# A change to a kernel

A Trainium2 kernel in raw Bass. Each change is traced through the code before it is run; then its result is given, and at the end why.

## The inputs

From the reference program:

~~~python
D_MODEL = 1024
BATCH = 1
SEQ = 256
DEPTH = 2
DEC_BATCH = 8
DEC_SEQ = 4
PAST_LEN = 2048
PAGE_SIZE = 128
SSD_HEAD_DIM = 64
SSD_INNER = D_MODEL
SSD_HEADS = SSD_INNER // SSD_HEAD_DIM
SSD_GROUPS = 2
SSD_HPG = SSD_HEADS // SSD_GROUPS
SSD_STATE = 128
SSD_CONV = 4
SSD_CHUNK = 128
SSD_CONV_DIM = SSD_INNER + 2 * SSD_GROUPS * SSD_STATE
SSD_IN = SSD_INNER + SSD_CONV_DIM + SSD_HEADS
RWKV_HEAD_DIM = 64
RWKV_DIM = D_MODEL
RWKV_HEADS = RWKV_DIM // RWKV_HEAD_DIM
RWKV_DECAY_LORA = 64
RWKV_A_LORA = 64
RWKV_GATE_LORA = 128
RWKV_IN = 3 * RWKV_DIM + RWKV_DECAY_LORA + RWKV_A_LORA + RWKV_GATE_LORA
RWKV_LN_EPS = 64e-5
MLA_HEADS = 8
MLA_NOPE = 128
MLA_ROPE = 64
MLA_QK = MLA_NOPE + MLA_ROPE
MLA_V = 128
MLA_Q_RANK = 512
MLA_KV_RANK = 256
MLA_IN = MLA_Q_RANK + MLA_KV_RANK + MLA_ROPE
MLA_OUT = MLA_HEADS * MLA_V
ROPE_BASE = 10000.0
Q_BLOCK = 128
IN_DIM = SSD_IN + RWKV_IN + MLA_IN
N_BRANCH = 3
D_FF = 2816
FFN_CONV = 3
NORM_EPS = 1e-6
~~~

The reference program's inputs, by name, type and shape:

~~~text
x_prompt: float32 [1, 256, 1024]
x_sample: float32 [8, 4, 1024]
cache_kv_latent: float32 [2, 160, 128, 256]
cache_k_rope: float32 [2, 160, 128, 64]
page_table: int32 [8, 16]
state_ssm: float32 [2, 8, 16, 64, 128]
state_ssm_conv: float32 [2, 8, 3, 1536]
state_rwkv: float32 [2, 8, 16, 64, 64]
state_rwkv_shift: float32 [2, 8, 3328]
state_ffn_conv: float32 [2, 8, 2, 5632]
norm_mix_g: float32 [2, 1024]
w_in: float32 [2, 1024, 6736]
ssd_conv_w: float32 [2, 4, 1536]
ssd_conv_b: float32 [2, 1536]
ssd_dt_bias: float32 [2, 16]
ssd_a_log: float32 [2, 16]
ssd_d: float32 [2, 16]
ssd_norm_g: float32 [2, 1024]
rwkv_shift_mu: float32 [2, 3328]
rwkv_w0: float32 [2, 1024]
rwkv_w_up: float32 [2, 64, 1024]
rwkv_a0: float32 [2, 1024]
rwkv_a_up: float32 [2, 64, 1024]
rwkv_g_up: float32 [2, 128, 1024]
rwkv_k_k: float32 [2, 1024]
rwkv_k_a: float32 [2, 1024]
rwkv_r_k: float32 [2, 16, 64]
rwkv_ln_g: float32 [2, 1024]
rwkv_ln_b: float32 [2, 1024]
mla_q_a_g: float32 [2, 512]
mla_w_q_b: float32 [2, 512, 8, 192]
mla_kv_a_g: float32 [2, 256]
mla_w_kb: float32 [2, 256, 8, 128]
mla_w_vb: float32 [2, 256, 8, 128]
mla_q_norm_g: float32 [2, 192]
mla_k_norm_g: float32 [2, 192]
w_gate: float32 [2, 1024, 3072]
b_gate: float32 [2, 3072]
w_o_ssd: float32 [2, 1024, 1024]
w_o_rwkv: float32 [2, 1024, 1024]
w_o_mla: float32 [2, 1024, 1024]
w_out: float32 [2, 1024, 1024]
norm_ffn_g: float32 [2, 1024]
ffn_w_up: float32 [2, 1024, 5632]
ffn_conv_w: float32 [2, 3, 5632]
ffn_conv_b: float32 [2, 5632]
ffn_w_down: float32 [2, 2816, 1024]
~~~

## The kernel

This version passes the check below. Parts that the changes do not touch are left out, as marked.

~~~python
from contextlib import ExitStack
import numpy as np
import concourse.bass as bass
from concourse import mybir
F32 = mybir.dt.float32
I32 = mybir.dt.int32
F32R = mybir.dt.float32r
ALU = mybir.AluOpType
ACT = mybir.ActivationFunctionType
AX = mybir.AxisListType
ds = bass.ds
P = 128
D = 1024
DT = D // P
SEQ = 256
# ... lines 16 to 18 left out
NSAM = NB * NS
T = SEQ + NSAM
# ... lines 21 to 27 left out
RWKV_IN = 3 * D + 256
RT = RWKV_IN // P
# ... lines 30 to 38 left out
CH = 64
RING = 3
BANK = 512
# ... lines 42 to 69 left out
        at, n = CCOL[name]
# ... lines 71 to 95 left out
    for n, (first, rows) in enumerate(TOK):
# ... lines 97 to 111 left out
    def __init__(self, eng, sem, base=0):
        self.eng, self.sem, self.base, self.n = eng, sem, base, 0
# ... lines 114 to 120 left out
    def col(self, name, j=0, n=None, rows=P):
        at, width = CCOL[name]
        return self.const[0:rows, at + j:at + (width if n is None else j + n)]
    def par(self, name, j=0, n=1):
        at, width = PCOL[name]
# ... lines 126 to 143 left out
    def sem(self, name):
        s = self.nc.alloc_semaphore(name + self.tag)
        self.sems.append(s)
        return s
    def sb(self, name, shape, dt=F32):
        return self.ctx.enter_context(self.nc.sbuf_tensor(name + self.tag, shape, dt))
# ... lines 150 to 174 left out
        banks = st.ps("x_banks", [P, 8, BANK])
# ... lines 176 to 201 left out
    at = (turn * RING + slot) * width + first_col
    sp.dma_start(ring[:, slot, :].rearrange("p (t n) -> p t n", n=width),
                 w[:, ds(at, width)].rearrange("(t p) n -> p t n", p=P)).then_inc(loaded[slot], 16)
def round_unit(nc, act, ring, heads, loaded, multiplied, rounded, turn, slot, first, per=16, tiles=DT * 2):
# ... lines 206 to 209 left out
def rest_unit(ops, eng, ring, heads, rests, rounded, split, turn, slot, tiles=DT * 2):
# ... lines 211 to 226 left out
        row = ds(page, 1)
# ... lines 228 to 232 left out
def mla_project(nc, k):
    w = k.ldram("w_in")
    with Stage(nc) as st:
# ... lines 236 to 246 left out
        banks = st.ps("mla_banks", [P, 8, BANK])
# ... lines 248 to 254 left out
        made, kept, squared = st.sem("products_made"), st.sem("products_kept"), st.sem("squared")
# ... lines 256 to 258 left out
        with st.block() as block:
# ... lines 260 to 315 left out
            def _(act):
# ... lines 317 to 337 left out
                for i in range(6):
# ... lines 339 to 341 left out
                    dst = k.cqT[:, i, :] if i < 4 else k.ckvT[:, i - 4, :]
# ... lines 343 to 400 left out
def mla_qkv(nc, k):
    with Stage(nc) as st:
# ... lines 403 to 409 left out
        banks = st.ps("qkv_banks", [P, 8, BANK])
# ... lines 411 to 415 left out
        turned, t_kept = st.sem("bank_turned"), st.sem("bank_kept")
# ... lines 417 to 430 left out
        with st.block() as block:
# ... lines 432 to 521 left out
            def _(act):
# ... lines 523 to 557 left out
                def turned_out(n):
                    first, rows = TOK[n]
                    for g, (what, part, half) in enumerate(GROUPS):
# ... lines 561 to 563 left out
                        if what == "q":
                            dst = (k.qnT, k.qrT)[part][0:r, 4 * half:4 * half + 4, first:first + rows]
# ... lines 566 to 628 left out
def mla_prompt(nc, k):
    with Stage(nc) as st:
# ... lines 631 to 633 left out
        rows = st.sb("sample_rows", [P, 6, DT, 32])
        banks = st.ps("attn_banks", [P, 8, BANK])
# ... lines 636 to 642 left out
        normed, turned, t_kept, out, o_kept, step = (st.sem(n) for n in ("probs_normed", "probs_turned", "probs_T_ready", "head_made", "head_kept", "dve_step"))
# ... lines 644 to 787 left out
def mla_absorb(nc, k):
    with Stage(nc) as st:
# ... lines 790 to 793 left out
        mask = st.sb("new_mask", [NSAM, NSAM])
        banks = st.ps("absorb_banks", [P, 8, BANK])
        turned, t_kept, made, qa_kept = st.sem("kb_turned"), st.sem("kb_T_kept"), st.sem("qa_made"), st.sem("qa_kept")
# ... lines 797 to 882 left out
def rwkv_sample_pool(nc, k, pool, step):
    c = Chain(pool, step)
    R, W, K, V, KK, KKA = range(6)
# ... lines 886 to 896 left out
        rows = slice(v0, v0 + VQ)
        S, tmp = k.state[:, rows, :], k.state_tmp[:, :, :]
# ... lines 899 to 909 left out
def cache_attention(nc, k):
# ... lines 911 to 922 left out
    with Stage(nc) as st:
# ... lines 924 to 927 left out
        sums = st.sb("latent_sums", [P, LW])
# ... lines 929 to 955 left out
        turned, headed, t_kept, keyed, scored, squared, summed, taken = (st.sem(n) for n in (
# ... lines 957 to 979 left out
        with st.block() as block:
# ... lines 981 to 1024 left out
            def _(pe):
# ... lines 1026 to 1046 left out
                def finish(b, slot, at):
# ... lines 1048 to 1058 left out
                    if at in VALUES:
# ... lines 1060 to 1063 left out
                        for j in range(*VALUES[at]):
                            g = j % 4
                            c = lat[:, slot, j, :] if j < PAGES else new_c1[:, :]
                            last = nc.tensor.matmul(mbank[32 * g:32 * g + 32, 0:LW], s[:, slot, j, :], c, start=j < 4, stop=j + 4 >= J,
                                                    skip_group_check=True)
# ... lines 1069 to 1216 left out
def ssd_project(nc, k):
    G, NZ, NX, NU = 2, 4, 6, 10
    ORDER = [NZ, NZ + 1, 0, NZ + 2, NZ + 3, 1, NZ + 4, NZ + 5, 2, 3, NU]
    AT = [ORDER.index(NZ + x) for x in range(NX)]
    W = 3 + SEQ + NB * (3 + NS)
    w = k.ldram("w_in")
    with Stage(nc) as st:
# ... lines 1224 to 1228 left out
        rows = st.sb("conv_last_rows", [3 + 3 * NB, SSD_CONV_DIM])
# ... lines 1230 to 1234 left out
        banks = st.ps("ssd_banks", [P, 8, BANK])
# ... lines 1236 to 1241 left out
        made, freed, step = (st.sem(n) for n in ("unit_made", "unit_evacuated", "dve_step"))
        vmade, v_kept = st.sem("latent_values_made"), st.sem("latent_values_kept")
        convolved, act_done, kept = (st.sem(n) for n in ("tile_convolved", "tile_activated", "last_kept"))
        turned, rows_kept, stored, dt_made = (st.sem(n) for n in ("rows_turned", "rows_kept", "rows_stored", "dt_made"))
# ... lines 1246 to 1248 left out
        with st.block() as block:
# ... lines 1250 to 1355 left out
            def _(dve):
# ... lines 1357 to 1380 left out
                def convolve(x):
# ... lines 1382 to 1384 left out
                    for j in range(4):
                        for g in range(G):
                            tap = k.par("ssd_conv_w", j * CT + t0 + g)
                            dst, src = acc[:, r, g, 0:W - 3], raw[:, r, g, j:j + W - 3]
# ... lines 1389 to 1412 left out
def merge(nc, k):
    N = 3 * DT
    NU = N + DT // 2
    wg = k.ldram("w_gate")
    with Stage(nc) as st:
# ... lines 1418 to 1422 left out
        banks = st.ps("merge_banks", [P, 8, BANK])
        loaded = [st.sem(f"weights_loaded{r}") for r in range(RING)]
        rounded, split, out_rounded, out_split = (st.sem(n) for n in ("weights_rounded", "weights_split", "outputs_rounded", "outputs_split"))
        made, gated, joined, step = (st.sem(n) for n in ("unit_made", "gate_ready", "unit_joined", "dve_step"))
# ... lines 1427 to 1436 left out
        SPLIT_AT = {2: 1, DT + 1: 2}
        with st.block() as block:
            @block.sync
            def _(sp):
                for u in range(NU):
# ... lines 1442 to 1444 left out
                    for g in range(2):
                        if u < N:
                            br, d = u // DT, u % DT
# ... lines 1448 to 1460 left out
            def _(pe):
# ... lines 1462 to 1466 left out
                for u in range(NU):
                    r, br = u % RING, u // DT
# ... lines 1469 to 1491 left out
            def _(act):
# ... lines 1493 to 1509 left out
                for u in range(N):
                    if u in SPLIT_AT:
                        br = SPLIT_AT[u]
# ... lines 1513 to 1531 left out
            def _(dve):
# ... lines 1533 to 1552 left out
                for u in range(N):
                    d = u % DT
                    if u in SPLIT_AT:
                        br = SPLIT_AT[u]
# ... lines 1557 to 1576 left out
def ffn(nc, k):
    W = 2 + SEQ + NB * (2 + NS)
    HT, ND = FT // 2, 2 * DT
    wu = k.ldram("ffn_w_up")
    with Stage(nc) as st:
# ... lines 1582 to 1591 left out
        rows = st.sb("conv_last_rows", [2 + 2 * NB, 3, BANK])
        banks = st.ps("ffn_banks", [P, 8, BANK])
        loaded = [st.sem(f"weights_loaded{r}") for r in range(RING)]
        rounded, split, act_rounded, act_split = (st.sem(n) for n in ("weights_rounded", "weights_split", "product_rounded", "product_split"))
        made, freed, convolved, silu_done, unit_done = (st.sem(n) for n in ("unit_made", "unit_evacuated", "unit_convolved", "silu_ready", "unit_done"))
        step, kept, turned, rows_kept = (st.sem(n) for n in ("dve_step", "pads_zero", "rows_turned", "rows_kept"))
# ... lines 1598 to 1787 left out
def store_x(nc, k):
    with Stage(nc) as st:
        x_tm = st.sb("x_tm", [P, 3, D])
        banks = st.ps("x_banks", [P, 6, BANK])
        turned, kept, stored = st.sem("x_turned"), st.sem("x_rows_ready"), st.sem("x_stored")
        with st.block() as block:
            @block.tensor
            def _(pe):
                for n, (first, rows) in enumerate(TOK):
                    for d in range(DT):
                        last = nc.tensor.transpose(banks[0:rows, 2 * n + d // 4, d % 4 * P:(d % 4 + 1) * P], k.xT[:, d, first:first + rows], k.col("ident"))
                    last.then_inc(turned, 1)
            @block.vector
            def _(dve):
                for n, (first, rows) in enumerate(TOK):
                    dve.wait_ge(turned, n + 1)
# ... lines 1804 to 1816 left out
        last = nc.tensor.matmul(total, k.col("ones"), sq[:, d, :], start=d == 0, stop=d == DT - 1, skip_group_check=True)
    last.then_inc(summed, 1)
def norm_inverse(nc, k, act, total, inv, summed, inverse):
    act.wait_ge(summed, 1)
    nc.scalar.activation(inv, total, ACT.Ln, bias=k.col("eps"), scale=1.0 / D).then_inc(inverse, 1)
# ... lines 1822 to 1835 left out
def rwkv_enter(nc, k):
# ... lines 1837 to 1848 left out
    KK = {10: 0, 12: 1, 16: 2, 19: 3}
# ... lines 1850 to 1857 left out
    with Stage(nc) as st:
# ... lines 1859 to 1873 left out
        rows = early[:, RWKV_IN + SSD_CONV_DIM:RWKV_IN + SSD_CONV_DIM + 4 * P].rearrange("p (t n) -> p t n", n=P)
        fconv_rows = k.fT[0:NB * 2, :, :].rearrange("p a b -> p (a b)")[:, 0:2 * D_FF]
        banks = st.ps("u_banks", [P, 8, BANK])
# ... lines 1877 to 1886 left out
        turned, rows_out, stored = st.sem("last_transposed"), st.sem("last_rows_ready"), st.sem("last_stored")
# ... lines 1888 to 1891 left out
        cum_ready, before, to_end, e_before, e_end, samples_kept = (st.sem(n) for n in (
            "decay_sums_ready", "sum_before_ready", "sum_to_end_ready", "exp_before", "exp_to_end", "kk_samples_kept"))
# ... lines 1894 to 1917 left out
        def two(buf, p, cols=slice(None)):
            return buf[:, 2 * p:2 * p + 2, cols]
        prompt = slice(0, SEQ)
        with st.block() as block:
# ... lines 1922 to 1953 left out
            def _(pe):
                def multiply(s):
                    r = s % RING
                    pe.wait_ge(split, s + 1)
                    if s >= 2:
                        pe.wait_ge(mixed, s - 1)
                    for t in range(DT):
                        if s == 0:
                            pe.wait_ge(rested, t + 1)
                        c = slice(t * P, (t + 1) * P)
                        last = product(nc, banks[:, s % 2, 0:T], heads[:, r, c], rests[:, r, c],
                                       k.hh[:, t, :], k.hl[:, t, :], t == 0, t == DT - 1)
                    last.then_inc(multiplied, 1)
# ... lines 1967 to 1981 left out
                def lora_g(d):
# ... lines 1983 to 1987 left out
                    nc.tensor.matmul(banks[:, 3 + 2 * (d % 2), 0:T], g_up[:, d * P:(d + 1) * P], k.fT[:, 25, :], start=True, stop=True).then_inc(g_made, 1)
# ... lines 1989 to 1998 left out
                def turn_last(first, n):
# ... lines 2000 to 2009 left out
                    last.then_inc(turned, 1)
# ... lines 2011 to 2052 left out
            def _(act):
# ... lines 2054 to 2059 left out
                def evacuate(s):
# ... lines 2061 to 2068 left out
                    nc.scalar.activation(k.fT[:, tile, :], banks[:, s % 2, 0:T], ACT.Copy, scale=keep_mu[:, tile:tile + 1]).then_inc(evacuated, 1)
                def sigmoids(d):
# ... lines 2071 to 2074 left out
                    nc.scalar.activation(k.aT[:, d, :], banks[:, 4 + d % 2, 0:T], ACT.Sigmoid, bias=k.par("rwkv_a0", d)).then_inc(a_sig, 1)
# ... lines 2076 to 2085 left out
                def root_logs(half):
                    four = E[:, 4 * half:4 * half + 4, :]
                    act.wait_ge(kk_cut, 4 * half + 4)
                    nc.scalar.activation(four, four, ACT.Ln).then_inc(root_log, 1)
# ... lines 2090 to 2093 left out
                def exps(p):
                    act.wait_ge(before, p + 1)
                    nc.scalar.activation(two(k.alphaT, p), two(k.alphaT, p), ACT.Exp, scale=-C).then_inc(e_before, 1)
                    act.wait_ge(to_end, p + 1)
                    nc.scalar.activation(two(k.kendT, p), two(k.kendT, p), ACT.Exp, scale=-C).then_inc(e_end, 1)
# ... lines 2099 to 2109 left out
                def grow(p):
                    act.wait_ge(alpha_ready, p + 1)
                    nc.scalar.copy(k.samT[:, 4, 2 * p:2 * p + 2, :], two(E, p, slice(SEQ, T))).then_inc(samples_kept, 1)
                    nc.scalar.activation(two(E, p, prompt), two(k.betaT, p), ACT.Exp, scale=C).then_inc(e_neg, 1)
                    act.wait_ge(e_neg, p + 1)
                    nc.scalar.activation(two(k.betaT, p), two(k.betaT, p), ACT.Exp, scale=-C).then_inc(e_cum, 1)
                def keep_last(first, n):
                    done = list(LAST.values()).index((first, n))
                    act.wait_ge(turned, done + 1)
# ... lines 2119 to 2124 left out
                for buf, name in ((k.dt_bias, "ssd_dt_bias"), (k.a_log, "ssd_a_log"), (k.ssd_d, "ssd_d"),
                                  (k.q_gain, "mla_q_norm_g"), (k.k_gain, "mla_k_norm_g")):
                    act.dma_start(buf[:, :], k.d[name][ds(k.layer, 1), :].to_broadcast([P, buf.shape[1]])).then_inc(small_in, 16)
                for s in range(N):
                    if s + 2 < N:
                        round_weights(s + 2)
                    if s == 1:
                        act.wait_ge(mixed, 1)
                        act.wait_ge(lo_zero, 2)
                        nc.scalar.activation(lo[0:64, 0, :], k.fT[0:64, 24, :], ACT.Tanh).then_inc(lo_ready, 1)
                        nc.scalar.copy(lo[64:128, 1, :], k.fT[64:128, 24, :]).then_inc(lo_ready, 1)
                    if s == 2:
                        act.wait_ge(mixed, 2)
                        nc.scalar.activation(k.fT[:, 25, :], k.fT[:, 25, :], ACT.Sigmoid).then_inc(lo_ready, 1)
# ... lines 2139 to 2172 left out
            def _(dve):
# ... lines 2174 to 2189 left out
                def scan(p):
                    dve.wait_ge(w_sig, 2 * p + 2)
                    for d in (2 * p, 2 * p + 1):
                        last = nc.vector.tensor_tensor_scan(k.betaT[:, d, :], k.col("keep"), k.alphaT[:, d, :], 0.0, ALU.mult, ALU.add)
                    last.then_inc(cum_ready, 1)
                    dve.wait_ge(cum_ready, p + 1)
                    nc.vector.tensor_tensor(two(k.alphaT, p), two(k.betaT, p), two(k.alphaT, p), ALU.subtract).then_inc(before, 1)
# ... lines 2197 to 2210 left out
                def turn_kk(p):
                    dve.wait_ge(kk_ready, p + 1)
                    dve.wait_ge(a_sig, 2 * p + 2)
                    nc.vector.tensor_tensor(two(k.aT, p), two(k.aT, p), two(E, p), ALU.mult).then_inc(b_ready, 1)
                    dve.wait_ge(e_before, p + 1)
                    nc.vector.scalar_tensor_tensor(two(k.alphaT, p), two(E, p, prompt), -1.0, two(k.alphaT, p), ALU.mult, ALU.mult).then_inc(alpha_ready, 1)
                def rk(p):
# ... lines 2218 to 2225 left out
                    nc.vector.tensor_tensor(two(r_f, p, prompt), two(r_f, p, prompt), two(k.betaT, p), ALU.mult).then_inc(rho_ready, 1)
                def beta(p):
                    dve.wait_ge(rho_ready, p + 1)
                    dve.wait_ge(e_neg, p + 1)
                    nc.vector.tensor_tensor(two(k.betaT, p), two(k.aT, p, prompt), two(E, p, prompt), ALU.mult).then_inc(beta_ready, 1)
                    dve.wait_ge(e_end, p + 1)
                    dve.wait_ge(beta_ready, p + 1)
                    nc.vector.tensor_tensor(two(k.aT, p, prompt), two(k.aT, p, prompt), two(k.kendT, p), ALU.mult).then_inc(bend_ready, 1)
                def kend(p):
                    dve.wait_ge(bend_ready, p + 1)
                    nc.vector.tensor_tensor(two(k.kendT, p), two(k_f, p, prompt), two(k.kendT, p), ALU.mult).then_inc(kend_ready, 1)
# ... lines 2237 to 2249 left out
                nc.vector.tensor_scalar(keep_mu[:, :], k.par("rwkv_shift_mu", 0, RT), -1.0, 1.0, ALU.mult, ALU.add).then_inc(kept_ready, 1)
# ... lines 2251 to 2259 left out
                for s in range(N):
                    if s + 2 < N:
                        weight_rest(s + 2)
                    if s == 0:
                        dve.wait_ge(s_turned, 1)
                        nc.vector.tensor_copy(k.shift_T[:, :, :], turn_shift.rearrange("p (t n) -> p t n", t=RT)).then_inc(s_copied, 1)
                        dve.wait_ge(s_copied, 1)
                    mix(s)
                    if s == 1:
                        for q, (dst, (src, out, n, width, t0)) in enumerate(zip((k.sconv_T, k.fconv_T, k.fconv_T), states)):
                            dve.wait_ge(s_turned, q + 2)
                            nc.vector.tensor_copy(dst[:, t0:t0 + n, :], out.rearrange("p (t n) -> p t n", t=n)).then_inc(s_copied, 1)
# ... lines 2272 to 2286 left out
                    if s in KEND:
                        kend(KEND[s])
                    if s >= ADD:
                        add_bonus(s - ADD)
def rwkv_tiles(nc, k):
    CHUNKS = SEQ // CH
# ... lines 2293 to 2311 stand in the diff
        gathered = st.sem("pages_gathered")
        def level_buf(n):
            return S if n % 2 else Ln
        def quads(g):
            for t in range(DT):
                yield (2 * g, t, 0), (2 * g + 1, t, 0), (2 * g, t, 1), (2 * g + 1, t, 1)
        def rows(half):
            return slice(64 * half, 64 * half + 64)
        def token_out(slot, c, t, p):
            return banks[rows(c % 2), 2 * slot + p, t * 64:(t + 1) * 64]
        def feature_out(slot, c, t, p):
            return banks[rows(p), 2 * slot + c % 2, t * 64:(t + 1) * 64]
        def by_feature(buf):
            return lambda c, t, p: buf[rows(p), t, c * CH:(c + 1) * CH]
        def by_token(buf):
# ... lines 2327 to 2332 stand in the diff
            return lambda c, t, p: buf[rows(p), c, t * 64:(t + 1) * 64]
        def token_eye(c, t, p):
            return k.col("ident64")[rows(c % 2), :]
        state_bank = {1: 2, 2: 4, 3: 3}
        def state(c):
            return H[:, 0, :] if c == 1 else S[:, c % CHUNKS, :]
        def both_banks(slot):
            return banks[:, 2 * slot:2 * slot + 2, :]
        def tiles(buf, g):
            return buf[:, 2 * g:2 * g + 2, :].rearrange("p c (t n) -> p (c t) n", n=64)
        def heads_beside(buf, g):
            return buf[:, 2 * g:2 * g + 2, :].rearrange("p b (u q n) -> p (b u) q n", q=2, n=64)
        def heads_apart(slot):
            return both_banks(slot).rearrange("p q (t n) -> p t q n", n=64)
        def mask(name):
            return k.col(name).unsqueeze(1).to_broadcast([P, 2 * DT, 64])
        def slot_tiles(slot):
            return both_banks(slot).rearrange("p c (t n) -> p (c t) n", n=64)
        with st.block() as block:
            @block.tensor
            def _(pe):
                def multiply(g, slot, lhs, rhs, written):
                    for quad in quads(g):
                        for c, t, p in quad:
                            last = nc.tensor.matmul(written(slot, c, t, p), lhs(c, t, p), rhs(c, t, p),
                                                    start=True, stop=True, skip_group_check=True)
                    return last
                def to_tokens(g, slot, lhs, rhs):
                    return multiply(g, slot, by_feature(lhs), by_feature(rhs), token_out)
                def in_tokens(g, slot, lhs, rhs):
                    return multiply(g, slot, lhs, rhs, token_out)
                def to_features(g, slot, lhs, rhs):
                    return multiply(g, slot, lhs, rhs, feature_out)
# ... lines 2366 to 2369 left out
                def turn_features(g, slot, buf):
                    return turn(slot, lambda t: buf[:, t, g * P:(g + 1) * P])
                def turn_tokens(g, slot, buf):
                    return turn(slot, lambda t: buf[:, 2 * g + t // 4, t % 4 * P:(t % 4 + 1) * P])
                for g in range(2):
                    to_tokens(g, g, k.alphaT, k.betaT).then_inc(made["l"], 1)
                for g in range(2):
# ... lines 2377 to 2411 stand in the diff
                        pe.wait_ge(kept["z"], 2 * (n - 1) + g + 1)
                        pe.wait_ge(x_kept[g], n)
# ... lines 2414 to 2442 stand in the diff
                            w = slice(t * 64, (t + 1) * 64)
                            last = nc.tensor.matmul(banks[rows(p), 6 + p, w], G[rows(p), c, w], state(c)[rows(p), w],
# ... lines 2445 to 2458 stand in the diff
                            w = slice(t * 64, (t + 1) * 64)
                            last = nc.tensor.matmul(banks[rows(p), state_bank[c], w], R[rows(p), c, w], state(c)[rows(p), w],
                                                    start=True, stop=True, skip_group_check=True)
                    last.then_inc(made["y_state"], 1)
                pe.wait_ge(kept["r"], 1)
# ... lines 2464 to 2478 left out
                for t in range(DT):
                    for p in range(2):
                        w = slice(t * 64, (t + 1) * 64)
                        last = nc.tensor.matmul(banks[rows(p), 6 + p, w], state(CHUNKS)[rows(p), w], k.col("ident64")[rows(p), :],
                                                start=True, stop=True, skip_group_check=True)
                last.then_inc(made["st"], 1)
            @block.scalar
            def _(act):
                def keep(n, g, dst, slot):
# ... lines 2488 to 2500 stand in the diff
                        nc.scalar.copy(Z[:, 2 * g:2 * g + 2, :], both_banks(2 * g + n % 2)).then_inc(kept["z"], 1)
# ... lines 2502 to 2508 stand in the diff
                keep("h", 1, H, 1)
                for g in range(2):
                    keep("y", g, y, 2 - 2 * g)
                act.wait_ge(made["st"], 1)
                for p in range(2):
                    nc.scalar.copy(state_rows[rows(p), :, :], banks[rows(p), 6 + p, :].rearrange("p (t n) -> p t n", n=64)).then_inc(kept["st"], 1)
            @block.gpsimd
            def _(pool):
                for n in range(6):
                    for g in range(2):
                        if n == 0:
                            pool.wait_ge(kept["l"], g + 1)
                        elif n == 1:
                            pool.wait_ge(made["kend"], 2)
                        else:
                            pool.wait_ge(made["z"], 2 * (n - 2) + g + 1)
# ... lines 2525 to 2546 stand in the diff
                for n in range(1, 6):
                    dve.wait_ge(made["x"], 2 * (n - 1) + 1)
                    nc.vector.tensor_copy(X[:, 0:2, :], both_banks((n - 1) % 2)).then_inc(x_kept[0], 1)
                    for g in range(2):
                        dve.wait_ge(made["y_inv"], 2 * (n - 1) + g + 1)
# ... lines 2552 to 2558 stand in the diff
                                            both_banks(3 - 3 * g).rearrange("p c (t n) -> p c t n", n=64),
                                            rho[:, :, g * P:(g + 1) * P].rearrange("p t (c n) -> p c t n", c=2), ALU.add).then_inc(kept["r"], 1)
                def add_from_state(c):
                    dve.wait_ge(made["y_state"], c)
# ... lines 2563 to 2569 stand in the diff
                    nc.vector.tensor_tensor(w.rearrange("p (t n) -> p t n", n=64), state(c).rearrange("p (t n) -> p t n", n=64),
                                            bc(k.chunk_decay[:, :, c], 64), ALU.mult).then_inc(weighted, 1)
                    dve.wait_ge(weighted, 2 * c - 1)
                    nc.vector.tensor_tensor(w, w, H[:, c, :], ALU.add).then_inc(weighted, 1)
                    dve.wait_ge(weighted, 2 * c)
                    dve.wait_ge(made["s"], c)
# ... lines 2576 to 2580 left out
                add_from_state(CHUNKS - 1)
            @block.sync
            def _(sp):
                copied = gather_pages(sp, k, GATHER["tiles"], gathered)
# ... lines 2585 to 2588 left out
def ssd_tiles(nc, k):
    SAM = 2
    cols = [slice(first, first + rows) for first, rows in TOK]
    with Stage(nc) as st:
# ... lines 2593 to 2604 left out
        banks = st.ps("ssd_banks", [P, 8, BANK])
        y_state = seq_T
# ... lines 2607 to 2626 left out
        with st.block() as block:
            @block.tensor
            def _(pe):
# ... lines 2630 to 2684 left out
                def update(b):
                    if b == 0:
                        pe.wait_ge(even_kept, 4)
                        pe.wait_ge(odd_kept, 4)
                    elif b % 2 == 0:
                        pe.wait_ge(nat_ready, b)
                    for t in range(DT):
                        r = slice(32 * (t % 4), 32 * (t % 4) + NSAM)
                        at = (2 * (b % 2) + t // 4) * P
                        last = one(banks[:, t % 4, at:at + P], xdd[r, 1, block_of(t)], b_by_seq[r, t // 4, b, :])
                    last.then_inc(up_made, 1)
# ... lines 2696 to 2798 left out
            def _(act):
                def decays(n, q, bank):
# ... lines 2801 to 2807 left out
                nc.scalar.activation(soft[:, :, :], soft[:, :, :], ACT.Ln, bias=k.col("ones", 0, 1)).then_inc(softened, 1)
# ... lines 2809 to 2856 left out
            def _(dve):
# ... lines 2858 to 2881 left out
                def keep(b):
                    dve.wait_ge(h_turned, b + 1)
                    if b >= 4:
                        dve.wait_ge(yo_made, 1)
                    nc.vector.tensor_copy(seq_T[:, b % 4, :], wide(2)).then_inc(odd_kept, 1)
# ... lines 2887 to 2891 left out
                nc.vector.tensor_tensor(dt[:, :, :], banks[:, 0, 0:48].rearrange("p (n h) -> p n h", n=3),
                                        k.dt_bias[:, :].unsqueeze(1).to_broadcast([P, 3, 16]), ALU.add).then_inc(biased, 1)
# ... lines 2894 to 2896 left out
                nc.vector.scalar_tensor_tensor(da[:, :, :], dt[:, :, :], -1.0, ea[:, :].unsqueeze(1).to_broadcast([P, 3, 16]), ALU.mult, ALU.mult).then_inc(da_ready, 1)
# ... lines 2898 to 2902 left out
                nc.vector.tensor_tensor(cb[:, :, :, :].rearrange("p n g l -> p (n g) l"), banks[:, 2, :].rearrange("p (n l) -> p n l", l=P),
                                        k.col("tri").unsqueeze(1).to_broadcast([P, 4, P]), ALU.mult).then_inc(cb_kept, 1)
                dve.wait_ge(cb_made, 2)
                nc.vector.tensor_tensor(cbs[:, :, :], banks[0:NSAM, 3, 0:2 * NSAM].rearrange("p (g l) -> p g l", g=2),
                                        k.col("segtri", rows=NSAM).unsqueeze(1).to_broadcast([NSAM, 2, NSAM]), ALU.mult).then_inc(cb_kept, 1)
# ... lines 2908 to 2923 left out
                nc.vector.tensor_tensor(Ms[:, :, :].rearrange("p (g h) l -> p g h l", g=2), Ms[:, :, :].rearrange("p (g h) l -> p g h l", g=2),
                                        cbs[:, :, :].unsqueeze(2).to_broadcast([NSAM, 2, 8, NSAM]), ALU.mult).then_inc(m_ready, 1)
# ... lines 2926 to 2961 left out
                sp.dma_start(k.ldram("p_ssm").rearrange("o (t h) p n -> (o h p) t n", h=2), xdd[:, 0, :].rearrange("p (t n) -> p t n", n=P)).then_inc(p_out, 16)
                sp.wait_ge(s_out, 16 * NB)
                sp.wait_ge(p_out, 16)
def layer_program(nc, k):
    def sb_in(scope, side="left"):
# ... lines 2967 to 2973 stand in the diff
        k.sam_bonus, k.sam_gate = sb("sam_bonus", [P, DT, NSAM]), sb("sam_gate", [P, DT, NSAM])
        k.samT = sb("samT", [P, 6, DT, NSAM])
        gates, cache = ExitStack(), ExitStack()
        with rw:
# ... lines 2978 to 2986 stand in the diff
            rwkv_enter(nc, k)
            k.first_w, k.state_rows = sb_in(gates, "right")("mla_w_first", [P, 2, 256]), sb_in(gates, "right")("prompt_state_rows", [P, DT, 64])
            rwkv_tiles(nc, k)
        k.o_mla = sb_in(lay)("o_mla", [P, HEADS, T])
        k.yT, k.qa = sb_in(lay)("ssd_yT", [P, DT, T]), sb_in(lay)("qa", [P, 2, NB, 32])
        under_y = k.yT[:, :, :].rearrange("p a b -> p (a b)")
        with ExitStack() as ml:
            sb = sb_in(ml)
# ... lines 2995 to 2999 left out
            with ExitStack() as m1:
                sb = sb_in(m1)
                k.qnT, k.qrT = sb("qnT", [P, HEADS, T]), sb("qrT", [ROPE, HEADS, T])
                with ExitStack() as m2:
                    sb = sb_in(m2)
# ... lines 3005 to 3043 left out
        def sb(name, shape, dt=F32):
            return ctx.enter_context(nc.sbuf_tensor(name, shape, dt))
# ... lines 3046 to 3096 left out
~~~

## The check

Each version is built for the chip and then run in the instruction-level simulator with its race detector on. The run must end, and the outputs must be finite and agree with the reference within bounds. A version can fail by a data race, a semaphore race, a deadlock, NaN or inf, wrong values, a read of memory that it has not written, or a refusal by the build. The simulator fills memory that was never written with NaN and refuses most reads of bytes that still belong to an earlier tile.

## Change 1, to the kernel above

~~~diff
--- before.py
+++ after.py
@@ -2293,19 +2293,22 @@
     with Stage(nc) as st:
         def flat(buf):
             return buf.rearrange("p a b -> p (a b)")[:, 0:CHUNKS * BANK].rearrange("p (c n) -> p c n", n=BANK)
-        L, Ln, X, Y, Z, BR, KR, v_tm = (st.sb(n, [P, CHUNKS, BANK]) for n in ("L", "L_level", "X", "Y", "Z", "BR", "KR", "v_tm"))
-        KA = Z
+        L, Ln = (st.sb(n, [P, CHUNKS, BANK]) for n in ("L", "L_level"))
+        BK, TV = st.sb("BR_and_KR", [P, CHUNKS, 1024]), st.sb("TK_and_v", [P, CHUNKS, 1024])
+        AK = st.sb("alpha_beside_kav", [P, 2, 16, 2, 64])
         kap, rho = k.fT[:, 8:16, :], k.fT[:, 0:8, :]
-        kav, bend_tm = flat(k.fT[:, 16:24, :]), flat(kap)
-        alpha_tm, kend_tm = flat(k.betaT[:, :, :]), flat(k.alphaT[:, :, :])
-        TA, TK, G, R = X, Z, L, Ln
+        X, Y = flat(k.betaT[:, :, :]), flat(k.fT[:, 16:24, :])
+        y = k.y_rows.rearrange("p n (c m) -> p (n c) m", c=2)
+        Z = KA = y
+        turned_pairs = [flat(kap), flat(k.alphaT[:, :, :])]
+        TA, G, R = X, L, Ln
         H, S = flat(k.bendT[:, :, :]), flat(k.kendT[:, :, :])
         state_rows = k.state_rows
-        y = k.y_rows.rearrange("p n (c m) -> p (n c) m", c=2)
         banks = st.ps("tile_banks", [P, 8, BANK])
-        made = {n: st.sem(f"{n}_made") for n in ("v", "l", "ka", "br", "kav", "kr", "alpha", "x", "z", "y_inv", "bend", "ta", "tk",
-                                                 "kend", "g", "r", "h", "s", "y", "y_state", "st")}
-        kept = {n: st.sem(f"{n}_kept") for n in made}
+        made = {n: st.sem(f"{n}_made") for n in ("v", "l", "ka_kr", "br", "kav", "alpha", "x", "z", "y_inv", "bend", "kend", "ta_tk",
+                                                 "g", "r", "h", "s", "y", "y_state", "st")}
+        kept = {n: st.sem(f"{n}_kept") for n in ("v", "l", "ka", "kr", "br", "kav", "alpha", "z", "y_inv", "bend", "kend", "ta", "tk",
+                                                 "g", "r", "h", "s", "y", "st")}
         x_kept = [st.sem(f"x_kept{g}") for g in range(2)]
         level_in, weighted = st.sem("level_masked"), st.sem("state_decayed")
         y_added = st.sem("y_from_state_added")
@@ -2327,6 +2330,34 @@
             return lambda c, t, p: buf[rows(c % 2), c - c % 2 + p, t * 64:(t + 1) * 64]
         def turned(buf):
             return lambda c, t, p: buf[rows(c % 2), c - c % 2 + t // 4, (2 * (t % 4) + p) * 64:(2 * (t % 4) + p + 1) * 64]
+        def own(buf):
+            return lambda c, t, p: buf[rows(c % 2), c, (2 * t + p) * 64:(2 * t + p + 1) * 64]
+        def other(buf):
+            return lambda c, t, p: buf[rows(1 - c % 2), c, (2 * t + p) * 64:(2 * t + p + 1) * 64]
+        def stacked(buf):
+            return lambda c, t, p: buf[:, c, (2 * t + p) * 64:(2 * t + p + 1) * 64]
+        def ends_of(c):
+            return turned_pairs[c // 2].rearrange("p (q a) n -> p q (a n)", q=2)[:, c % 2, :]
+        def own_end(c, t, p):
+            return ends_of(c)[rows(c % 2), (2 * t + p) * 64:(2 * t + p + 1) * 64]
+        def stacked_ends(c, t, p):
+            return ends_of(c)[:, (2 * t + p) * 64:(2 * t + p + 1) * 64]
+        def ka_tile(c, t, p):
+            return KA[rows(1 - c % 2), c - c % 2 + t // 4, (2 * (t % 4) + p) * 64:(2 * (t % 4) + p + 1) * 64]
+        def alpha_and_rho(c, t, p):
+            a = t * SEQ + c * CH
+            apart = 3 * DT * SEQ + t * T - t * SEQ
+            return k.rw[rows(p), a:a + 2 * apart].rearrange("p (q d) -> p q d", q=2)[:, :, 0:64]
+        def alpha_and_kav(c, t, p):
+            return AK[rows(c % 2), c // 2, 2 * t + p, :, :]
+        def beside_out(half, g, t, p):
+            n = 2 * t + p
+            return banks[rows(half), 4 * g + n // 4, n % 4 * 128:(n % 4 + 1) * 128].rearrange("p (q n) -> p q n", q=2)
+        def beside(g, q):
+            return banks[:, 4 * g:4 * g + 4, :].rearrange("p b (u q n) -> p (b u) q n", q=2, n=64)[:, :, q, :]
+        def head_out(slot, c, t, p):
+            n = 2 * t + p
+            return banks[rows(c % 2), 2 * slot + n // 8, n % 8 * 64:(n % 8 + 1) * 64]
         def turned_back(buf):
             return lambda c, t, p: buf[rows(p), c - c % 2 + t // 4, (2 * (t % 4) + c % 2) * 64:(2 * (t % 4) + c % 2 + 1) * 64]
         def by_head(buf):
@@ -2377,35 +2408,34 @@
                     turn_features(g, 2 + g, k.fT[:, 16:24, :]).then_inc(made["v"], 1)
                 for g in range(2):
                     pe.wait_ge(kept["l"], g + 1)
-                    to_tokens(g, g, k.betaT, rho).then_inc(made["br"], 1)
+                    multiply(g, g, by_feature(k.betaT), by_feature(rho), head_out).then_inc(made["br"], 1)
                 for g in range(2):
                     pe.wait_ge(kept["v"], g + 1)
                     turn_features(g, 2 + g, k.alphaT).then_inc(made["alpha"], 1)
                 for g in range(2):
-                    pe.wait_ge(kept["br"], g + 1)
-                    to_tokens(g, g, kap, k.alphaT).then_inc(made["ka"], 1)
-                for g in range(2):
-                    pe.wait_ge(kept["alpha"], g + 1)
-                    to_tokens(g, 2 + g, kap, rho).then_inc(made["kr"], 1)
+                    pe.wait_ge(kept["alpha" if g else "br"], 2)
+                    for quad in quads(g):
+                        for c, t, p in quad:
+                            last = nc.tensor.matmul(beside_out(1 - c % 2, g, t, p), by_feature(kap)(c, t, p), alpha_and_rho(c, t, p),
+                                                    start=True, stop=True, skip_group_check=True)
+                    last.then_inc(made["ka_kr"], 1)
                 for g in range(2):
                     pe.wait_ge(kept["ka"], g + 1)
-                    in_tokens(g, g, by_token(KA), turned(v_tm)).then_inc(made["kav"], 1)
-                for g in range(2):
                     pe.wait_ge(kept["kr"], g + 1)
-                    turn_features(g, 2 + g, k.bendT).then_inc(made["bend"], 1)
-                pe.wait_ge(kept["kav"], 2)
-                turn_features(0, 1, k.kendT).then_inc(made["kend"], 1)
-                pe.wait_ge(kept["bend"], 2)
-                turn_features(1, 3, k.kendT).then_inc(made["kend"], 1)
+                    multiply(g, 2 * g, ka_tile, other(TV), head_out).then_inc(made["kav"], 1)
+                    turn_features(g, 2 * g + 1, k.bendT).then_inc(made["bend"], 1)
+                for g in range(2):
+                    pe.wait_ge(kept["kav"], g + 1)
+                    turn_features(g, 2 * g, k.kendT).then_inc(made["kend"], 1)
                 for g in range(2):
                     pe.wait_ge(level_in, g + 1)
+                    pe.wait_ge(kept["bend"], g + 1)
+                    pe.wait_ge(kept["kend"], g + 1)
                     in_tokens(g, 2 * g, by_token(level_buf(0)), token_eye).then_inc(made["z"], 1)
                 for n in range(1, 6):
                     for g in range(2):
                         pe.wait_ge(level_in, 2 * n + g + 1)
                         pe.wait_ge(kept["y_inv"], 2 * (n - 1) + g + 1)
-                        if n == 1:
-                            pe.wait_ge(kept["kend"], g + 1)
                         to_features(g, 2 * g + n % 2, by_token(level_buf(n)), turned(Y)).then_inc(made["z"], 1)
                         turn_tokens(g, 2 * g + (n - 1) % 2, Y).then_inc(made["x"], 1)
                     for g in range(2):
@@ -2414,29 +2444,25 @@
                         in_tokens(g, 2 * g + (n - 1) % 2, turned_back(X), by_head(Z)).then_inc(made["y_inv"], 1)
                 for g in range(2):
                     pe.wait_ge(kept["y_inv"], 10 + g + 1)
-                    in_tokens(g, 2 * g + 1, turned(Y), turned(alpha_tm)).then_inc(made["ta"], 1)
-                    in_tokens(g, 2 * g, turned(Y), by_token(kav)).then_inc(made["tk"], 1)
-                def update(g, slot):
                     for quad in quads(g):
                         for c, t, p in quad:
-                            nc.tensor.matmul(feature_out(slot, c, t, p), turned(bend_tm)(c, t, p), by_token(TK)(c, t, p),
-                                             start=True, stop=False, skip_group_check=True)
-                        for c, t, p in quad:
-                            last = nc.tensor.matmul(feature_out(slot, c, t, p), turned(kend_tm)(c, t, p), turned(v_tm)(c, t, p),
-                                                    start=False, stop=True, skip_group_check=True)
-                    last.then_inc(made["h"], 1)
+                            last = nc.tensor.matmul(beside_out(c % 2, g, t, p), turned(Y)(c, t, p), alpha_and_kav(c, t, p),
+                                                    start=True, stop=True, skip_group_check=True)
+                    last.then_inc(made["ta_tk"], 1)
+                def update(g, slot):
+                    to_features(g, slot, stacked_ends, stacked(TV)).then_inc(made["h"], 1)
                 pe.wait_ge(kept["ta"], 1)
-                to_features(0, 1, by_token(TA), turned(bend_tm)).then_inc(made["g"], 1)
                 pe.wait_ge(kept["tk"], 1)
+                to_features(0, 1, turned(TA), own_end).then_inc(made["g"], 1)
                 update(0, 0)
                 pe.wait_ge(kept["ta"], 2)
-                to_features(0, 3, by_token(TA), by_token(BR)).then_inc(made["r"], 1)
                 pe.wait_ge(kept["tk"], 2)
-                to_features(1, 2, by_token(TA), turned(bend_tm)).then_inc(made["g"], 1)
+                to_features(0, 3, turned(TA), own(BK)).then_inc(made["r"], 1)
+                to_features(1, 2, turned(TA), own_end).then_inc(made["g"], 1)
                 pe.wait_ge(kept["g"], 1)
                 update(1, 1)
                 pe.wait_ge(kept["h"], 1)
-                to_features(1, 0, by_token(TA), by_token(BR)).then_inc(made["r"], 1)
+                to_features(1, 0, turned(TA), own(BK)).then_inc(made["r"], 1)
                 def advance(c):
                     for t in range(DT):
                         for p in range(2):
@@ -2445,14 +2471,7 @@
                                                     start=True, stop=True, skip_group_check=True)
                     last.then_inc(made["s"], 1)
                 def inner(g, slot):
-                    for quad in quads(g):
-                        for c, t, p in quad:
-                            nc.tensor.matmul(feature_out(slot, c, t, p), by_token(BR)(c, t, p), by_token(TK)(c, t, p),
-                                             start=True, stop=False, skip_group_check=True)
-                        for c, t, p in quad:
-                            last = nc.tensor.matmul(feature_out(slot, c, t, p), by_token(KR)(c, t, p), turned(v_tm)(c, t, p),
-                                                    start=False, stop=True, skip_group_check=True)
-                    last.then_inc(made["y"], 1)
+                    to_features(g, slot, stacked(BK), stacked(TV)).then_inc(made["y"], 1)
                 def from_state(c):
                     for t in range(DT):
                         for p in range(2):
@@ -2488,13 +2507,22 @@
                     act.wait_ge(made[n], g + 1)
                     nc.scalar.copy(dst[:, 2 * g:2 * g + 2, :], both_banks(slot)).then_inc(kept[n], 1)
                 for g in range(2):
-                    keep("v", g, v_tm, 2 + g)
-                for g in range(2):
-                    keep("alpha", g, alpha_tm, 2 + g)
-                for g in range(2):
-                    keep("kav", g, kav, g)
-                for g in range(2):
-                    keep("bend", g, bend_tm, 2 + g)
+                    keep("l", g, L, g)
+                for g in range(2):
+                    act.wait_ge(made["v"], g + 1)
+                    for q in range(2):
+                        last = nc.scalar.copy(TV[rows(1 - q), 2 * g + q, :], both_banks(2 + g)[rows(q)].rearrange("p a n -> p (a n)"))
+                    last.then_inc(kept["v"], 1)
+                for g in range(2):
+                    act.wait_ge(made["alpha"], g + 1)
+                    nc.scalar.copy(AK[:, g, :, 0, :], slot_tiles(2 + g)).then_inc(kept["alpha"], 1)
+                for g in range(2):
+                    act.wait_ge(made["kav"], g + 1)
+                    nc.scalar.copy(AK[:, g, :, 1, :], slot_tiles(2 * g)).then_inc(kept["kav"], 1)
+                    act.wait_ge(made["bend"], g + 1)
+                    for q in range(2):
+                        last = nc.scalar.copy(ends_of(2 * g + q)[rows(q)], both_banks(2 * g + 1)[rows(q)].rearrange("p a n -> p (a n)"))
+                    last.then_inc(kept["bend"], 1)
                 for n in range(1, 6):
                     for g in range(2):
                         act.wait_ge(made["z"], 2 * n + g + 1)
@@ -2502,7 +2530,8 @@
                     act.wait_ge(made["x"], 2 * (n - 1) + 2)
                     nc.scalar.copy(X[:, 2:4, :], both_banks(2 + (n - 1) % 2)).then_inc(x_kept[1], 1)
                 for g in range(2):
-                    keep("ta", g, TA, 2 * g + 1)
+                    act.wait_ge(made["ta_tk"], g + 1)
+                    nc.scalar.copy(tiles(TA, g), beside(g, 0)).then_inc(kept["ta"], 1)
                 keep("g", 0, G, 1)
                 keep("h", 0, H, 0)
                 keep("g", 1, G, 2)
@@ -2525,22 +2554,26 @@
                         nc.gpsimd.tensor_tensor(tiles(level_buf(n), g), tiles(L, g), mask(f"level{n}"), ALU.mult).then_inc(level_in, 1)
             @block.vector
             def _(dve):
-                def keep(n, g, dst, slot):
-                    dve.wait_ge(made[n], g + 1)
-                    nc.vector.tensor_copy(dst[:, 2 * g:2 * g + 2, :], both_banks(slot)).then_inc(kept[n], 1)
-                def keep_masked(n, g, dst, slot, name):
-                    dve.wait_ge(made[n], g + 1)
-                    nc.vector.tensor_tensor(tiles(dst, g), slot_tiles(slot), mask(name), ALU.mult).then_inc(kept[n], 1)
-                for g in range(2):
-                    keep("l", g, L, g)
-                for g in range(2):
-                    keep_masked("br", g, BR, g, "le64")
-                for g in range(2):
-                    keep_masked("ka", g, KA, g, "lt64")
-                for g in range(2):
-                    keep_masked("kr", g, KR, 2 + g, "le64")
-                for g in range(2):
-                    keep("kend", g, kend_tm, 2 * g + 1)
+                def half_mask(name, half):
+                    return k.col(name)[rows(half), :].unsqueeze(1).to_broadcast([64, 2 * DT, 64])
+                def chunk_tiles(buf, half, c):
+                    return buf[rows(half), c, :].rearrange("p (u n) -> p u n", n=64)
+                for g in range(2):
+                    dve.wait_ge(made["br"], g + 1)
+                    for q in range(2):
+                        last = nc.vector.tensor_tensor(chunk_tiles(BK, q, 2 * g + q), slot_tiles(g)[rows(q)], half_mask("le64", q), ALU.mult)
+                    last.then_inc(kept["br"], 1)
+                for g in range(2):
+                    dve.wait_ge(made["ka_kr"], g + 1)
+                    nc.vector.tensor_tensor(tiles(KA, g), beside(g, 0), mask("lt64"), ALU.mult).then_inc(kept["ka"], 1)
+                    for q in range(2):
+                        last = nc.vector.tensor_tensor(chunk_tiles(BK, 1 - q, 2 * g + q), beside(g, 1)[rows(1 - q)], half_mask("le64", 1 - q), ALU.mult)
+                    last.then_inc(kept["kr"], 1)
+                for g in range(2):
+                    dve.wait_ge(made["kend"], g + 1)
+                    for q in range(2):
+                        last = nc.vector.tensor_copy(ends_of(2 * g + q)[rows(1 - q)], both_banks(2 * g)[rows(q)].rearrange("p a n -> p (a n)"))
+                    last.then_inc(kept["kend"], 1)
                 for g in range(2):
                     dve.wait_ge(made["z"], g + 1)
                     nc.vector.tensor_tensor(heads_beside(Y, g), heads_apart(2 * g), k.col("ident64").unsqueeze(1).unsqueeze(1).to_broadcast([P, DT, 2, 64]), ALU.add).then_inc(kept["y_inv"], 1)
@@ -2552,7 +2585,10 @@
                         dve.wait_ge(kept["y_inv"], 2 * (n - 1) + g + 1)
                         nc.vector.tensor_tensor(heads_beside(Y, g), heads_apart(2 * g + (n - 1) % 2), heads_beside(Y, g), ALU.add).then_inc(kept["y_inv"], 1)
                 for g in range(2):
-                    keep("tk", g, TK, 2 * g)
+                    dve.wait_ge(made["ta_tk"], g + 1)
+                    for q in range(2):
+                        last = nc.vector.tensor_copy(chunk_tiles(TV, q, 2 * g + q), beside(g, 1)[rows(q)])
+                    last.then_inc(kept["tk"], 1)
                 for g in range(2):
                     dve.wait_ge(made["r"], g + 1)
                     nc.vector.tensor_tensor(R[:, 2 * g:2 * g + 2, :].rearrange("p c (t n) -> p c t n", n=64),
@@ -2563,7 +2599,7 @@
                     dve.wait_ge(kept["y"], c // 2 + 1)
                     nc.vector.tensor_tensor(y[:, c, :], banks[:, state_bank[c], :], y[:, c, :], ALU.add).then_inc(y_added, 1)
                 for c in range(1, CHUNKS):
-                    w = kav[:, c, :]
+                    w = Y[:, c, :]
                     dve.wait_ge(kept["h"], c // 2 + 1)
                     if c > 1:
                         dve.wait_ge(kept["s"], c - 1)
@@ -2967,7 +3003,10 @@
         return lambda name, shape: scope.enter_context(nc.sbuf_tensor(name, shape, F32, side=side))
     with ExitStack() as lay:
         rw = ExitStack()
-        k.fT = sb_in(rw)("fT", [P, RT, T])
+        k.rw = sb_in(rw)("rwkv_features", [P, 3 * DT * SEQ + RT * T + DT * T])
+        k.decays = k.rw[:, 0:3 * DT * SEQ].rearrange("p (n d t) -> p n d t", n=3, d=DT)
+        k.fT = k.rw[:, 3 * DT * SEQ:3 * DT * SEQ + RT * T].rearrange("p (a b) -> p a b", b=T)
+        k.aT = k.rw[:, 3 * DT * SEQ + RT * T:].rearrange("p (a b) -> p a b", b=T)
         sb = sb_in(lay, "right")
         k.o_rwkv = sb("o_rwkv", [P, DT, T])
         k.y_rows = k.o_rwkv[:, :, :].rearrange("p a b -> p (a b)")[:, 0:2 * D].rearrange("p (n d) -> p n d", n=2)
@@ -2978,9 +3017,7 @@
             sb = sb_in(gates, "right")
             k.gT, k.bonusT = sb("gT", [P, DT, SEQ]), sb("bonusT", [P, DT, SEQ])
             sb = sb_in(rw)
-            k.decays = sb("decay_operands", [P, 3, DT, SEQ])
             k.alphaT, k.betaT, k.kendT = (k.decays[:, n, :, :] for n in range(3))
-            k.aT = sb("aT_then_bendT", [P, DT, T])
             k.bendT = k.aT
             k.chunk_decay = sb("chunk_decay", [P, DT, SEQ // CH])
             k.first_in, k.state_stored = nc.alloc_semaphore("first_mla_weights_loaded"), nc.alloc_semaphore("prompt_state_stored")
~~~

### Trace

1. The hunks, in order.
- Allocation: eight [P,4,512] buffers become L, Ln, BK, TV and AK. X moves to betaT, Y to fT[16:24], and Z=KA=y. TA=X. `turned_pairs` lies over kap and alphaT. The semaphores are renamed.
- Helpers: `own`, `other`, `stacked`, `ends_of`, `own_end`, `stacked_ends`, `ka_tile`, `alpha_and_rho`, `alpha_and_kav`, `beside_out`, `beside`, `head_out`.
- PE start: br uses `head_out`; ka and kr become one `made["ka_kr"]`; kav, bend and kend get new slots.
- PE middle: `made["ta_tk"]` goes into banks 4g..4g+3; update and inner use K=128.
- Scalar: keeps l, v, alpha, kav, bend and ta.
- Vector: keeps br, ka, kr, kend and tk; w moves into Y.
- Layer: fT, decays and aT become views of `k.rw`.

2. Space. Before, 8 buffers of 8 KiB took 64 KiB. Now L and Ln take 16, BK 16, TV 16 and AK 2·16·2·64·4 = 16 KiB, again 64. `k.rw` holds 6144 + 26·288 + 8·288 = 15936 floats, the same sum as its three parts. There is no growth.

3. Does `alpha_and_rho` stay in range and hit rho? Its base is t·256 + c·64 in decays n=0, which is alphaT. Adding 6144 + 32t gives 6144 + 288t + 64c, which is rho tile t. For t=7, c=3 the slice ends at 1984 + 2·6368 = 14720, below 15936. The addresses are right.

4. Do the new layouts agree?
- `tiles(KA,g)` index u equals 2t+p, and `ka_tile` reads 8(t//4)+2(t%4)+p = 2t+p at half 1-c%2, where `beside_out(1 - c % 2, ...)` wrote it.
- v goes to TV half 1-q and TK to half q; BR goes to BK half q and KR to half 1-q. The K=128 product therefore sums BR·TK + KR·v.
- bend sits in half q of `ends_of` and kend in half 1-q, matching TK and v.
- AK holds alpha at q=0 and kav at q=1, so the two outputs are TA and TK.
Values agree, and every half has a writer.

5. Are aliases overwritten early? `turned_pairs[0]` (kap) is first written after `made["bend"]` 1, issued behind both ka_kr groups. alphaT is likewise finished. Pool writes S (kendT) at n=1 after `pool.wait_ge(made["kend"], 2)`. Y's first write follows `made["z"]`, behind the v transposes. Z is written after `made["z"]` 3, behind both kav groups. X as betaT is written after `made["x"]`, behind br. TA lands after `made["ta_tk"]`, behind the last `turned_back(X)`. The Trainium skill's tensor engine page states that matmuls complete in program order, so each of these closes.

6. Bank reuse on PE, early part. br in slot g waits for kept l g+1. alpha in slot 2+g waits for kept v g+1. ka_kr for g=0 fills banks 0-3 after kept br 2; g=1 fills 4-7 after kept alpha 2. kav 0 in banks 0,1 and bend 0 in banks 2,3 wait for kept ka 1 and kr 1. kend 0 in banks 0,1 waits for kept kav 1. z waits for kept bend and kept kend. Slot 1 at n=1 is covered by that bend wait, so removing the `n == 1` wait loses nothing.

7. Could the queues block? Scalar runs l, v, alpha, kav0, bend0, kav1, bend1. PE needs l for br, v for alpha and Vector's ka/kr for kav. Vector runs br, ka/kr and kend. PE issues kav0 and bend0 before kav1, in the order Scalar takes them. No printed cycle exists.

8. Which row tile writes which bank? For br, `by_feature` contracts over rows(p), while `head_out` writes rows(c%2) of bank 2·slot + n//8. With t=0, c=0, p=0 uses row tile 0 and p=1 uses row tile 64; both write half 0 of bank 2·slot. The old `token_out` put p in separate banks. ka_kr repeats this: n=0 and n=1 both fall in bank 4g, same half, from different row tiles. The Trainium skill's PSUM page says that two TensorE writes from different row tiles into one bank and quadrant collide when they overlap. No semaphore stands between adjacent matmuls of a quad. This is a suspect place, though whether the simulator models concurrency inside PE is not shown.

9. Who evacuates ta_tk? Scalar has `act.wait_ge(made["ta_tk"], g + 1)` and then `nc.scalar.copy(tiles(TA, g), beside(g, 0))`. Vector has `dve.wait_ge(made["ta_tk"], g + 1)` and then `nc.vector.tensor_copy(chunk_tiles(TV, q, 2 * g + q), beside(g, 1)[rows(q)])`. For g=0 both wait for value 1, and both read banks 0-3, Scalar at columns 0-63 of each 128 and Vector at 64-127.

10. Does anything order those two readers? Scalar's preceding wait is `made["x"]` 10 and its last kept is x_kept[1]. Vector's preceding work is the y_inv add for n=5, g=1. Neither waits for kept ta or kept tk; only PE does. For g=0 Scalar can be released immediately, while Vector may still be on y_inv 12, so on a chip the first pair could miss by luck. For g=1, PE needs y_inv 12 first, so both engines can be at ta_tk 2 together on banks 4-7. Vector's q=0 and q=1 copies read partitions 0-63 and 64-127, all inside Scalar's range. The PSUM page of the Trainium skill counts a ScalarE read with a VectorE read in one bank and quadrant as a collision, disjoint columns included. Before the change ta used slot 2g+1 and tk slot 2g, so the readers had separate banks.

11. Other shared readings. ka and kr both leave on Vector, in one queue. kav and bend leave on Scalar while kend leaves on Vector, but kend is made only after kept kav in that slot, and bend is in the other slot. After ta_tk, g waits for kept ta 1 and tk 1, and r waits for both at 2. w in Y is written after kept h, behind ta_tk. These hold.

12. Forecast. Values, aliases, space and counts hold. The unordered Scalar and Vector reads of banks 4g..4g+3 after `made["ta_tk"]` lead, with the mixed row tiles of br and ka_kr beside them. Both are PSUM bank conflicts. The remaining doubt is whether the detector counts two reads, or PE against itself.

Verdict before the run: it fails with a data race (chance of passing: 32 in 100).

### Result

The version failed with a data race.

~~~text
PsumBankConflict: PSUM bank conflict (core 0): PE WRITE(tile_banks_3) and the earlier PE WRITE(tile_banks_3) both use PSUM bank 0, partitions 0-31, and nothing orders them: the earlier instruction is PE instruction #889 and engine PE is only synchronized with PE instructions through #840. PSUM collision: two Tensor Engine matmuls from different row tiles (stationary operands at SBUF partitions 0 and 64, tiling mode 64x64) write the same PSUM bank quadrant (partitions 0-63 and 0-63) without ordering. The PE array runs different row tiles of one tiling mode concurrently; on trn2 this is NRT error 1004 (PSUM_COLLISION) at 4 or more fp32 columns per matmul and silently wrong sums at 1-2 columns.
Prior Instruction I-2520 :  PE Matmult wait:S[l_kept_3]>=1 out=[dt.float32@tile_banks_3_set:[[4096, 64], [1, 64]]] in=[dt.float32@rwkv_features_set+6144:[[15936, 64], [1, 64]], dt.float32@rwkv_features_set+2048:[[15936, 64], [1, 64]]] start_tensor_calc=True stop_tensor_calc=True tile_size=(64, 64) tile_position=(0, 0) 
Current Instruction I-2522 :  PE Matmult out=[dt.float32@tile_banks_3_set+64:[[4096, 64], [1, 64]]] in=[dt.float32@rwkv_features_set+1026048:[[15936, 64], [1, 64]], dt.float32@rwkv_features_set+1021952:[[15936, 64], [1, 64]]] start_tensor_calc=True stop_tensor_calc=True tile_size=(64, 64) tile_position=(64, 0) 
~~~

## Trying a fix

Step 8 found it: `tile_position=(0, 0)` and `(64, 0)` are br's p=0 and p=1, placed 64 columns apart in bank 0 by `head_out`. Each p needs its own bank in br and ka_kr. Step 10's unordered ta_tk readers need a wait too.

~~~diff
--- before.py
+++ after.py
@@ -2344,5 +2344,5 @@
             return ends_of(c)[:, (2 * t + p) * 64:(2 * t + p + 1) * 64]
         def ka_tile(c, t, p):
-            return KA[rows(1 - c % 2), c - c % 2 + t // 4, (2 * (t % 4) + p) * 64:(2 * (t % 4) + p + 1) * 64]
+            return KA[rows(1 - c % 2), c - c % 2 + p, t * 64:(t + 1) * 64]
         def alpha_and_rho(c, t, p):
             a = t * SEQ + c * CH
@@ -2409,5 +2409,5 @@
                 for g in range(2):
                     pe.wait_ge(kept["l"], g + 1)
-                    multiply(g, g, by_feature(k.betaT), by_feature(rho), head_out).then_inc(made["br"], 1)
+                    to_tokens(g, g, k.betaT, rho).then_inc(made["br"], 1)
                 for g in range(2):
                     pe.wait_ge(kept["v"], g + 1)
@@ -2417,5 +2417,5 @@
                     for quad in quads(g):
                         for c, t, p in quad:
-                            last = nc.tensor.matmul(beside_out(1 - c % 2, g, t, p), by_feature(kap)(c, t, p), alpha_and_rho(c, t, p),
+                            last = nc.tensor.matmul(beside_out(1 - c % 2, g, 4 * p + t // 2, t % 2), by_feature(kap)(c, t, p), alpha_and_rho(c, t, p),
                                                     start=True, stop=True, skip_group_check=True)
                     last.then_inc(made["ka_kr"], 1)
@@ -2556,5 +2556,7 @@
             def _(dve):
                 def half_mask(name, half):
-                    return k.col(name)[rows(half), :].unsqueeze(1).to_broadcast([64, 2 * DT, 64])
+                    return k.col(name)[rows(half), :].unsqueeze(1).unsqueeze(1).to_broadcast([64, DT, 2, 64])
+                def chunk_pairs(buf, half, c):
+                    return buf[rows(half), c, :].rearrange("p (t q n) -> p t q n", q=2, n=64)
                 def chunk_tiles(buf, half, c):
                     return buf[rows(half), c, :].rearrange("p (u n) -> p u n", n=64)
@@ -2562,5 +2564,5 @@
                     dve.wait_ge(made["br"], g + 1)
                     for q in range(2):
-                        last = nc.vector.tensor_tensor(chunk_tiles(BK, q, 2 * g + q), slot_tiles(g)[rows(q)], half_mask("le64", q), ALU.mult)
+                        last = nc.vector.tensor_tensor(chunk_pairs(BK, q, 2 * g + q), heads_apart(g)[rows(q)], half_mask("le64", q), ALU.mult)
                     last.then_inc(kept["br"], 1)
                 for g in range(2):
@@ -2568,5 +2570,6 @@
                     nc.vector.tensor_tensor(tiles(KA, g), beside(g, 0), mask("lt64"), ALU.mult).then_inc(kept["ka"], 1)
                     for q in range(2):
-                        last = nc.vector.tensor_tensor(chunk_tiles(BK, 1 - q, 2 * g + q), beside(g, 1)[rows(1 - q)], half_mask("le64", 1 - q), ALU.mult)
+                        last = nc.vector.tensor_tensor(chunk_pairs(BK, 1 - q, 2 * g + q), beside(g, 1)[rows(1 - q)].rearrange("p (q t) n -> p t q n", q=2),
+                                                       half_mask("le64", 1 - q), ALU.mult)
                     last.then_inc(kept["kr"], 1)
                 for g in range(2):
@@ -2587,4 +2590,5 @@
                 for g in range(2):
                     dve.wait_ge(made["ta_tk"], g + 1)
+                    dve.wait_ge(kept["ta"], g + 1)
                     for q in range(2):
                         last = nc.vector.tensor_copy(chunk_tiles(TV, q, 2 * g + q), beside(g, 1)[rows(q)])
~~~

br returns to bank 2·slot+p. ka_kr uses head number 8p+t, so p=0 takes banks 4g, 4g+1 and p=1 takes 4g+2, 4g+3. KA is read in that order, and the copies into BK restore 2t+p. Waiting for kept ta separates the ta_tk readers without a cycle, since Scalar needs nothing of tk. Buffers and counts stay. The remaining risks are the split of the strided PSUM view and a hidden fault resting on left-out lines. Chance of passing: 77 in 100.

The patched version passed the check.

The run confirms that giving each p its own bank passes the check; it was not run on a chip. The patch cures the reported fault, but gives up `head_out` for br, and the overlap of the ta and tk copies of one group; the tk copy of g=0 may still overlap the ta copy of g=1, which reads other banks. That wait was not tested alone. "Scalar needs nothing of tk" holds only for the ta copies: `keep("g", 0, G, 1)` needs `made["g"]`, which PE makes after kept tk 1. No cycle follows.

## Why change 1 failed

By the Trainium skill's PSUM page, two row tiles may not write one bank and quadrant at once. Within one tiling mode, an index that selects the row tile must therefore select the bank or the quadrant too, unless a wait or an explicit drain orders the writes. Before the change, `token_out` used bank `2 * slot + p`. `kav` and `ta_tk` may keep the packed helpers, because there c fixes both the row tile and the output half. A chip would be harmed: at 64 columns per matmul the page gives error 1004.

The trace in hindsight. The forecast of a data race was right. Step 8 found the reported pair but did not rank it first. Step 12 is wrong to let the Scalar and Vector reads "lead": the `br` writes come far earlier, and nothing orders the matmuls of one quad. The result settles the doubt about "PE against itself": the detector does model it. Whether it counts the two readers of step 10 no run shows, since the check stopped earlier and the patched version orders them with a wait. That hazard is real by the Trainium skill's PSUM page. Step 8 is the deciding one that holds.

To carry over. When a matmul's output layout is repacked, list for each PSUM bank and quadrant the start partitions of the operands that write it; if, within one tiling mode, an index such as p selects the row tile, it must also select the bank or the output quadrant, or a wait or an explicit drain must separate the writes.
